# A change to a kernel

A Trainium2 kernel in Tile for eight cores. Each change is traced through the code before it is run; then its result is given, and at the end why.

## The inputs

From the reference program:

~~~python
D_MODEL = 1024
BATCH = 1
SEQ = 512
DEPTH = 2
ATT_HEADS = 8
ATT_HEAD_DIM = 64
ATT_ROPE_DIM = ATT_HEAD_DIM // 4
ATT_ROPE_THETA = 500000.0
DILATED_GROUPS = ((128, 1), (512, 4), (2048, 16))
RET_HEADS = 8
RET_QK_DIM = 64
RET_V_DIM = 2 * RET_QK_DIM
RET_THETA = 10000.0
RET_CHUNK = 128
D_FF = 4 * D_MODEL
PLE_DIM = 256
NORM_EPS = 1e-6
GN_EPS = 1e-5
MASK_VALUE = -1e30
ATT_W = ATT_HEADS * ATT_HEAD_DIM
RET_QK_W = RET_HEADS * RET_QK_DIM
RET_V_W = RET_HEADS * RET_V_DIM
IN_SPLITS = (ATT_W, ATT_W, ATT_W, RET_QK_W, RET_QK_W, RET_V_W, RET_V_W, D_MODEL, D_MODEL)
IN_WIDTH = sum(IN_SPLITS)
kernel_name = "hybrid_dilated_attn_retention_block"
_drawn_inputs = setup_float32
def setup_float32(seed: int = 0) -> dict:
    key = jax.random.key(0)
    ks = jax.random.split(key, 16)
    def dense(k, shape, fan_in):
        return jax.random.normal(k, shape, jnp.float32) * (fan_in ** -0.5)
    def gain(k):
        return 1.0 + 0.05 * jax.random.normal(k, (DEPTH, D_MODEL), jnp.float32)
    expo = 5.0 + jnp.arange(RET_HEADS, dtype=jnp.float32)
    base_logit = jnp.log(jnp.exp2(expo) - 1.0)
    ret_decay_logit = base_logit[None, None, :] + 0.1 * jax.random.normal(ks[10], (DEPTH, 2, RET_HEADS), jnp.float32)
    return {
        "x": jax.random.normal(ks[0], (BATCH, SEQ, D_MODEL), jnp.float32),
        "p": jax.random.normal(ks[1], (DEPTH, BATCH, SEQ, PLE_DIM), jnp.float32),
        "w_in": dense(ks[2], (DEPTH, D_MODEL, IN_WIDTH), D_MODEL),
        "w_att_out": dense(ks[3], (DEPTH, ATT_W, D_MODEL), ATT_W),
        "w_ret_out": dense(ks[4], (DEPTH, RET_V_W, D_MODEL), RET_V_W),
        "w_out": dense(ks[5], (DEPTH, D_MODEL, D_MODEL), D_MODEL),
        "w_mlp_up": dense(ks[6], (DEPTH, D_MODEL, D_FF), D_MODEL),
        "w_mlp_down": dense(ks[7], (DEPTH, D_FF, D_MODEL), D_FF),
        "w_ple_gate": dense(ks[8], (DEPTH, D_MODEL, D_MODEL), D_MODEL),
        "w_ple_proj": dense(ks[9], (DEPTH, PLE_DIM, D_MODEL), PLE_DIM),
        "ret_decay_logit": ret_decay_logit,
        "norm_mix_pre": gain(ks[11]),
        "norm_mix_post": gain(ks[12]),
        "norm_mlp_pre": gain(ks[13]),
        "norm_mlp_post": gain(ks[14]),
        "norm_ple": gain(ks[15]),
    }
def setup_float32(seed=0):
    import zlib
    import numpy as np
    out = dict(_drawn_inputs(seed))
    spreads = {}
    factors = {}
    for name, (base, spread) in spreads.items():
        noise = np.random.default_rng([zlib.crc32(name.encode()), seed]).standard_normal(out[name].shape)
        drawn = base * np.exp(spread * noise) if base else spread * noise
        out[name] = __import__('jax').numpy.asarray(drawn.astype(out[name].dtype))
    for name, factor in factors.items():
        out[name] = (out[name] * factor).astype(out[name].dtype)
    return out
def setup_inputs():
    return {k: jnp.asarray(v).astype(jnp.bfloat16) for k, v in setup_float32(0).items()}
~~~

## The kernel

This version passes the check below. Parts that the changes do not touch are left out, as marked.

~~~python
import numpy as np
import ml_dtypes
from concourse import mybir
import concourse.bass as bass
AF = mybir.ActivationFunctionType
ALU = mybir.AluOpType
BF = mybir.dt.bfloat16
F32 = mybir.dt.float32
AX = ("core_a", "core_b", "hbm")
NEPS, GEPS = 1e-6, 1e-5
L, S, D = 2, 512, 1024
def input_shard_spec():
    return {
        "x": (None, AX, None),
        "p": (None, None, AX, None),
        "w_mlp_up": (None, None, AX),
        "w_mlp_down": (None, AX, None),
        "ret_decay_logit": (None, None, AX),
    }
def _tables():
    pos = np.arange(S).reshape(8, 2, 32).transpose(1, 0, 2).reshape(-1).astype(np.float64)
    cosA = np.ones((128, S))
# ... lines 23 to 45 left out
    code = np.array([255, 0, 53, 84])[m]
# ... lines 47 to 50 left out
    bf = np.concatenate([np.eye(128), perm, sel.reshape(128, 64), np.tile(np.eye(32), (4, 4)) / D, cosA * sc_q, sinA * sc_q, cosA * sc_k, sinA * sc_k], 1)
    return bf.astype(ml_dtypes.bfloat16), code.astype(np.uint8)
def kernel(tc, ins, outs):
    nc = tc.nc
    G = [list(range(8))]
    V, A, T, PO = nc.vector, nc.scalar, nc.tensor, nc.gpsimd
# ... lines 57 to 62 left out
    with ExitStack() as es:
        cp = es.enter_context(tc.sbuf_pool(name="consts", bufs=1))
        wp = es.enter_context(tc.sbuf_pool(name="w", bufs=1))
# ... lines 66 to 70 left out
        ET = mybir.EngineType
        es.enter_context(tc.manual_schedule(engines={ET.PE, ET.Activation, ET.DVE, ET.SP, ET.Pool}))
        def load(o, i, eng=None):
            (eng or nc.sync).dma_start(out=o, in_=i)
        GR = range(2)
        xh = wp.tile([128, 512], BF, name="xh", tag="xh")
        for hf in range(2):
            load(xh[hf * 64:hf * 64 + 64, :], ins["x"][0, :, hf * 512:hf * 512 + 512], (nc.sync, A)[hf])
        cb = cp.tile([128, 2496], BF, name="cb")
        load(cb[:, 0:448], dbf[:, 0:448], A)
        pre = cp.tile([128, 2], F32, name="pre")
        V.memset(pre[:], 0.0)
        A.activation(out=pre[:], in_=pre[:], func=AF.Exp)
        lnm = cp.tile([128, 3, 384], F32, name="lnm")
# ... lines 85 to 87 left out
        nhalf = cp.tile([128, 4], F32, name="nhalf")
        V.memset(nhalf[:], -0.5)
        itab = cp.tile([128, 128], F32, name="itab")
        PO.iota(itab[:], pattern=[[1, 128]], base=128, channel_multiplier=-1, allow_small_or_imprecise_dtypes=True)
        dl = cp.tile([128, 4], BF, name="dl")
        load(dl[:], ins["ret_decay_logit"].rearrange("a b c -> (a b c)").unsqueeze(0).to_broadcast([128, 4]), PO)
        load(cb[:, 448:2496], dbf[:, 448:2496], PO)
        dtab = cp.tile([128, 800], F32, name="dtab")
        for q in range(4):
            PO.iota(dtab[32 * q:32 * q + 32], pattern=[[1, 800]], base=-288 - 64 * q, channel_multiplier=-1, allow_small_or_imprecise_dtypes=True)
        wz = cp.tile([128, 384], BF, name="wz")
        V.memset(wz[:], 0.0)
        m2 = cp.tile([128, 128], F32, name="m2")
        m4 = cp.tile([128, 128], F32, name="m4")
        mt = cp.tile([128, 128], F32, name="mt")
        def add_diag(o, a, b):
            V.tensor_scalar(out=mt[:], in0=itab[:], scalar1=o, scalar2=1.0 / D, op0=ALU.is_equal, op1=ALU.mult)
            V.tensor_tensor(out=a[:], in0=b[:], in1=mt[:], op=ALU.add)
        V.tensor_scalar(out=m2[:], in0=itab[:], scalar1=128.0, scalar2=1.0 / D, op0=ALU.is_equal, op1=ALU.mult)
        add_diag(64.0, m2, m2)
        add_diag(192.0, m2, m2)
        gate_t = cp.tile([1, 32], BF, name="gate_t")
        misc = pk.tile([128, 512], F32, name="misc")
        cnt = {"gate": 0, "stat": 0}
        def gate(t):
            i = cnt["gate"]
            cnt["gate"] += 1
            load(gate_t[0:1, i:i + 1], t)
        def warm(n):
            for _ in range(n):
                T.matmul(misc[:, 128:512], lhsT=wz[:, 0:128], rhs=wz[:], start=True, stop=True)
        gains = {}
        def load_gain(l, nm):
            t = wp.tile([128, 256], BF, name=f"g_{nm}", tag=f"g_{nm}")
            load(t[:], ins[nm][l].rearrange("(q n) -> q n", q=4).unsqueeze(1).to_broadcast([4, 32, 256]))
            gains[nm] = t
        W = {}
        WIN = ((0, 64, 0), (1536, 64, 64), (512, 64, 128), (2048, 64, 192), (1024, 64, 640), (2560, 128, 704),
               (3584, 128, 256), (4608, 256, 384))
        def win_tile():
            return wp.tile([128, 8, 832], BF, name="win", tag="win")
        def load_win(w, l, lo, hi):
            src = ins["w_in"][l]
            for base, wd, dst in WIN[lo:hi]:
                load(w[:, :, dst:dst + wd], src[:, bass.ds(pid * wd + base, wd)].rearrange("(k p) n -> p k n", p=128))
        def load_big(l, key, nm, kt, n, ch, order=None, new=True):
            if new:
                W[key] = wp.tile([128, kt, n], BF, name=key, tag={"wout": "wsq", "wgate": "wsq"}.get(key, key))
            w = W[key]
            src = ins[nm][l].rearrange("(k p) n -> p k n", p=128)
            for k in (order or range(0, kt, ch)):
                load(w[:, k:k + ch, :], src[:, k:k + ch, :])
        gh = wp.tile([128, 512], BF, name="gh", tag="gh")
# ... lines 141 to 144 left out
        def full():
            return pf.tile([128, 512], F32, name="mm", tag="mm")
        def half():
            return full()[:, 0:256]
        def means(s, n=1, m=None):
            i = cnt["stat"] % 32
            cnt["stat"] += 1
            ps = misc[:, 4 * i:4 * i + n]
            parts = s if isinstance(s, list) else [s]
            for k, x in enumerate(parts):
                T.matmul(ps, lhsT=(m or m4)[:], rhs=x, start=k == 0, stop=k == len(parts) - 1)
            return ps
        def small(nm, n=1):
            return sp.tile([128, n], F32, name=nm, tag=nm, bufs=4)
        def sq_sum(src, acc=None, scale=1.0):
            n = src.shape[-1]
            junk = sp.tile([128, 256], BF, name="junk", tag="junk", bufs=2)
            if acc is None:
                acc = small("ss")[:]
            A.activation(out=junk[:, 0:n], in_=src, func=AF.Square, scale=scale, accum_out=acc)
            return acc
        def powr(x, n=1):
            r = small("pw", 4)
            PO.tensor_tensor(out=r[:, 0:n], in0=x, in1=nhalf[:, 0:n], op=ALU.pow)
            return r
        def plus_eps(ps, n=1):
            x = small("rx", 2)
            V.tensor_scalar(out=x[:, 0:n], in0=ps, scalar1=NEPS, scalar2=None, op0=ALU.add)
            return x[:, 0:n]
        KO = (0, 2, 4, 6, 1, 3, 5, 7)
        JS = (slice(0, 128), slice(128, 256))
        def transpose_u(u, uT, j, eng):
            tp = pt.tile([128, 4, 32], BF, name="tp", tag="tp")
            T.transpose(tp[:].rearrange("p q r -> p (q r)"), u[:, JS[j]], ident)
            if eng is A:
                A.copy(out=uT[:, j], in_=tp[:])
            else:
                V.tensor_copy(out=uT[:, j], in_=tp[:])
        def utiles():
            return sp.tile([128, 256], BF, name="u", tag="u", bufs=4), sp.tile([128, 2, 4, 32], BF, name="uT", tag="uT", bufs=4)
        def views(uT):
            return [uT[:, j, q] for j in range(2) for q in range(4)]
        def gather2(srcs, dsts):
            with tc.collective(replica_groups=G, shared_outs=[d[:] for d in dsts], sems=len(dsts)) as cc:
                incs = []
                for s, t, d in zip(cc.sems, srcs, dsts):
                    incs.append(cc.remote_dma_broadcast_einops(d[:], t, remote_sem=s, repeat="R p f -> S p R f"))
                for s, d, i in zip(cc.sems, dsts, incs):
                    cc.wait_inc(s, i, acquire=[d[:]])
        class Exchange:
            def __init__(self, dsts):
                self.cm = tc.collective(replica_groups=G, shared_outs=[d[:] for d in dsts], sems=len(dsts))
                self.cc = self.cm.__enter__()
                self.i = 0
            def send(self, dst, src, **pattern):
                s = self.cc.sems[self.i]
                self.i += 1
                inc = self.cc.remote_dma_broadcast_einops(dst, src, remote_sem=s, **pattern)
                self.cc.wait_inc(s, inc, acquire=[dst])
            def close(self):
                self.cm.__exit__(None, None, None)
        def ua_tiles(g):
            return [ap.tile([128, 8, 128], BF, name=f"ua{g}{j}", tag=f"ua{g}{j}", bufs=2) for j in range(2)]
        def gather_u(X, uT, uas):
            for j in range(2):
                X.send(uas[j][:], uT[:, j].rearrange("p q r -> p (q r)"), repeat="R p f -> S p R f")
            return [u[:, :, 32 * q:32 * q + 32] for u in uas for q in range(4)]
        def row_mm(ps, lts, w, kks, order):
            for kk in kks:
                for q in range(4):
                    T.matmul(ps[32 * q:32 * q + 32, 0:256], lhsT=lts[kk], rhs=w[:, order[kk], 256 * q:256 * q + 256],
                             start=kk == 0, stop=kk == 7, tile_position=(0, 32 * q))
        def scaled_u(h, r, gain):
            u, uT = utiles()
            for j in range(2):
                V.scalar_tensor_tensor(out=u[:, JS[j]], in0=h[:, JS[j]], scalar=r, in1=gain[:, JS[j]], op0=ALU.mult, op1=ALU.mult)
            return u, uT
        warm(9)
        ssx = small("ss")
        xj = sp.tile([128, 512], BF, name="xj", tag="pe")
        A.activation(out=xj[:], in_=xh[:], func=AF.Square, accum_out=ssx[:])
        lg = cp.tile([128, 4], F32, name="lg")
        t0 = cp.tile([128, 4], F32, name="lg0")
        t1 = cp.tile([128, 4], F32, name="lg1")
        V.tensor_copy(out=lg[:], in_=dl[:])
        V.tensor_scalar(out=t0[:], in0=lg[:], scalar1=0.0, scalar2=None, op0=ALU.min)
        V.scalar_tensor_tensor(out=t1[:], in0=t0[:], scalar=2.0, in1=lg[:], op0=ALU.mult, op1=ALU.subtract)
        A.activation(out=t1[:], in_=t1[:], func=AF.Exp)
        xas = [ap.tile([128, 8, 128], BF, name=f"xa{i}", tag=("part00", "part01", "part10", "part11")[i]) for i in range(4)]
        X = Exchange(xas)
        rx = powr(plus_eps(means(ssx[:], 1, m2)))
        warm(3)
        K0 = (0, 4, 1, 5, 2, 6, 3, 7)
        xu = sp.tile([128, 512], BF, name="xu", tag="pe")
        xT = [ap.tile([128, 2, 64], BF, name=f"xT{i}", tag=("qT", "kT", "va", "vr")[i]) for i in range(4)]
        for a, b in ((0, 128), (128, 256), (256, 512)):
            V.scalar_tensor_tensor(out=xu[:, a:b], in0=xh[:, a:b], scalar=rx[:, 0:1], in1=gh[:, a:b], op0=ALU.mult, op1=ALU.mult)
        for i in range(4):
            tp = pt.tile([128, 2, 64], BF, name="tp", tag="tp")
            T.transpose(tp[:].rearrange("p h r -> p (h r)"), xu[:, i * 128:i * 128 + 128], ident)
            if i % 2:
                V.tensor_copy(out=xT[i][:], in_=tp[:])
            else:
                A.copy(out=xT[i][:], in_=tp[:])
        for i in range(4):
            X.send(xas[i][:], xT[i][:].rearrange("p k r -> p (k r)"), repeat="R p f -> S p R f")
        X.close()
        xvs = [x[:, :, 64 * j:64 * j + 64] for x in xas for j in range(2)]
        ua = [[x[:, :, 32 * g:32 * g + 32] for x in xvs] for g in GR]
        V.tensor_scalar(out=t1[:], in0=t1[:], scalar1=1.0, scalar2=None, op0=ALU.add)
        A.activation(out=t1[:], in_=t1[:], func=AF.Ln)
        gate(xT[3][0:1, 1, 0:1])
        code = sp.tile([128, 1152], mybir.dt.uint8, name="code", tag="sm")
        load(code[:], dff[:, :])
        load_win(win, 0, 4, 6)
        load_win(win, 0, 6, 7)
        load_win(win, 0, 7, 8)
        xb = [sp.tile([128, 256], BF, name=f"xb{g}", tag="u", bufs=4) for g in GR]
        for g in GR:
            load(xb[g][:], ins["x"][0, 32 * g:32 * g + 32].rearrange("r (q n) -> q r n", q=4))
        V.tensor_tensor(out=lg[:], in0=t0[:], in1=t1[:], op=ALU.subtract)
        nlg = cp.tile([128, 4], F32, name="nlg")
        V.tensor_scalar(out=nlg[:], in0=lg[:], scalar1=-1.0, scalar2=None, op0=ALU.mult)
        def decay(l):
            e = cp.tile([128, 800], F32, name=f"E{l}", tag="E")
            V.tensor_scalar(out=e[:], in0=dtab[:], scalar1=nlg[:, 2 * l + 1:2 * l + 2], scalar2=None, op0=ALU.mult)
            V.scalar_tensor_tensor(out=e[:], in0=dtab[:], scalar=lg[:, 2 * l:2 * l + 1], in1=e[:], op0=ALU.mult, op1=ALU.min)
            A.activation(out=e[:], in_=e[:], func=AF.Exp)
            return e
        def dist(tab, b):
            o = 288 - 256 * (b % 2) - 32 * (b // 2)
            return tab[:, o:o + 512].rearrange("p (c g r) -> p g c r", g=2, r=32)
        def gcr(t):
            return t.rearrange("p (g c r) -> p g c r", g=2, r=32)
        E = [decay(0)]
        V.tensor_copy(out=m4[:], in_=cb[:, 320:448])
        warm(5)
        COL = {"A": 0, "B": 128, "G": 256, "a": 384, "b": 512}
        def phase(win, ko=KO):
            return {
                "win": win, "ps": {}, "ko": ko,
                "x": [sp.tile([128, 512], BF, name="rp_x", tag="rp_x") for _ in range(2)],
                "qk": [ap.tile([128, 512], BF, name=nm, tag=nm) for nm in ("qT", "kT")],
                "va": ap.tile([128, 4, 2, 64], BF, name="va", tag="va"),
                "vr": ap.tile([128, 4, 128], BF, name="vr", tag="vr"),
                "sg": ap.tile([128, 512], F32, name="sg", tag="sg"),
                "sng": ap.tile([128, 8, 2, 64], BF, name="sng", tag="sng"),
            }
        def gs(g):
            return slice(256 * g, 256 * g + 256)
        def proj(P, nm, g, k0, k1):
            if k0 == 0:
                P["ps"][nm, g] = half()
            ps = P["ps"][nm, g]
            for kk in range(k0, k1):
                T.matmul(ps[:], lhsT=P["win"][:, P["ko"][kk], COL[nm]:COL[nm] + 128], rhs=ua[g][kk], start=kk == 0, stop=kk == 7)
        def ab_evac(P, i, g):
            A.copy(out=P["x"][i][:, gs(g)], in_=P["ps"]["AB"[i], g][:])
        def rope_mm(P, i, g):
            P["ps"]["s", i, g] = sw = half()
            T.matmul(sw[:], lhsT=perm, rhs=P["x"][i][:, gs(g)], start=True, stop=True)
        def rope_dve(P, i, g):
            x, sw = P["x"][i], P["ps"]["s", i, g]
            cos, sin = ((cosq, sinq), (cosk, sink))[i]
            a = sp.tile([128, 256], BF, name="rp_a", tag="rp_a")
            V.tensor_tensor(out=a[:], in0=x[:, gs(g)], in1=cos[:, gs(g)], op=ALU.mult)
            b = sp.tile([128, 256], BF, name="rp_b", tag="rp_b")
            V.tensor_tensor(out=b[:], in0=sw[:], in1=sin[:, gs(g)], op=ALU.mult)
            V.tensor_tensor(out=P["qk"][i][:, gs(g)], in0=a[:], in1=b[:], op=ALU.add)
        def vproj(P, g, hb, k0=0, k1=8):
            if hb == 0 and k0 == 0:
                P["ps"]["v", g] = full()[:, 0:384].rearrange("p (b n) -> p b n", b=2)
            for kk in range(k0, k1):
                for o in range(4):
                    T.matmul(P["ps"]["v", g][32 * o:32 * o + 32, hb], lhsT=ua[g][kk][:, 4 * hb + o, :], rhs=P["win"][:, P["ko"][kk], 640:832],
                             start=kk == 0, stop=kk == 7, tile_position=(0, 32 * o))
        def vevac(P, g):
            pv = P["ps"]["v", g]
            A.copy(out=P["vr"][:, 2 * g:2 * g + 2], in_=pv[:, :, 64:192])
            for dup in range(2):
                A.copy(out=P["va"][:, 2 * g:2 * g + 2, dup], in_=pv[:, :, 0:64])
        def g_act(P, g):
            P["ps"]["t", g] = tg = sp.tile([128, 256], F32, name="tgr", tag="tgr", bufs=3)
            A.activation(out=tg[:], in_=P["ps"]["G", g][:], func=AF.Tanh, scale=0.5)
        def g_dve(P, g):
            V.scalar_tensor_tensor(out=P["sg"][:, gs(g)], in0=P["ps"]["t", g][:], scalar=1.0, in1=P["ps"]["G", g][:], op0=ALU.add, op1=ALU.mult)
        def gab_act(P, i, g):
            A.activation(out=P["sng"][:, :, i, 32 * g:32 * g + 32], in_=P["ps"]["ab"[i], g][:].rearrange("p (s r) -> p s r", s=8), func=AF.Tanh, scale=0.5)
        P = phase(win, K0)
        for k0, k1 in ((0, 2), (2, 4), (4, 8)):
            for nm in "AB":
                for g in GR:
                    proj(P, nm, g, k0, k1)
        for i in range(2):
            for g in GR:
                ab_evac(P, i, g)
        load_big(0, "watt", "w_att_out", 4, 1024, 1)
        load_big(0, "wret", "w_ret_out", 8, 1024, 1)
        load_gain(0, "norm_mix_post")
        load_gain(0, "norm_mlp_pre")
        word = (0, 2, 4, 6, 1, 3, 5, 7)
        for l in range(L):
            last = l + 1 == L
            if l:
                gate(ua_gate)
                load_big(l, "wret", "w_ret_out", 8, 1024, 1)
                load_gain(l, "norm_mix_post")
                load_gain(l, "norm_mlp_pre")
            load_big(l, "wout", "w_out", 8, 1024, 1, order=word[:8 if l else 3])
            rope_mm(P, 0, 0)
            rope_dve(P, 0, 0)
            vproj(P, 0, 0)
            rope_mm(P, 1, 0)
            rope_dve(P, 1, 0)
            if not l:
                lnf = lnm[:].rearrange("p g n -> p (g n)")
                V.tensor_scalar(out=lnf, in0=code[:], scalar1=255.0, scalar2=-1e30, op0=ALU.is_equal, op1=ALU.mult)
                V.scalar_tensor_tensor(out=lnf, in0=code[:], scalar=float(np.log(2.0) / 53), in1=lnf, op0=ALU.mult, op1=ALU.add)
            vproj(P, 0, 1)
            vevac(P, 0)
            if l:
                proj(P, "A", 1, 0, 8)
                ab_evac(P, 0, 1)
                proj(P, "B", 1, 0, 8)
                ab_evac(P, 1, 1)
            rope_mm(P, 0, 1)
# ... lines 371 to 376 left out
            qT, kT = P["qk"]
            va, vr, sg, sng = P["va"], P["vr"], P["sg"], P["sng"]
            sna = ap.tile([128, 8, 64], BF, name="sna", tag="sna")
            snr = ap.tile([128, 8, 64], BF, name="snr", tag="snr")
            rca = ap.tile([128, 8, 64], BF, name="rca", tag="rca")
            rcr = ap.tile([128, 8, 64], BF, name="rcr", tag="rcr")
            rcg = ap.tile([128, 8, 2, 64], BF, name="rcg", tag="rcg")
            X = Exchange([rca, rcr, rcg])
            AT = [None] * 4
            dg, pes = [None] * 4, [None] * 4
            st = {}
            qps, rps, sms = {}, {}, {}
            def qk_mm(b):
                if b < 2:
                    qps[b] = full()
                    rps[b] = full()
                else:
                    rps[b] = full()
                    qps[b] = full()
                T.matmul(qps[b][:], lhsT=qT[0:64, b * 128:b * 128 + 128], rhs=kT[0:64, :], start=True, stop=True)
                T.matmul(rps[b][:], lhsT=kT[64:128, b * 128:b * 128 + 128], rhs=qT[64:128, :], start=True, stop=True)
            def mask_max(b):
                sm = sp.tile([128, 512], F32, name="sm", tag="sm")
                nmax = small("nmax")
                lo, g = 128 - 128 * (b % 2), 1 - b // 2
                V.tensor_tensor_reduce(out=sm[:].rearrange("p (g n) -> p g n", g=2), in0=qps[b][:].rearrange("p (g n) -> p g n", g=2),
                                       in1=lnm[:, g:g + 2, lo:lo + 256], scale=-1.0, scalar=3.0e38,
                                       op0=ALU.add, op1=ALU.min, accum_out=nmax[:])
                sms[b] = (sm, nmax)
            def expo(b):
                sm, nmax = sms[b]
                pe = sp.tile([128, 512], BF, name="pe", tag="pe")
                rs = small("rs")
                A.activation(out=pe[:], in_=sm[:], func=AF.Exp, scale=-1.0, bias=nmax[:], accum_out=rs[:])
                pes[b] = (pe, rs)
            def decay_mul(b):
                at = ap.tile([128, 512], BF, name="AT", tag="AT", bufs=4)
                V.tensor_tensor(out=gcr(at[:]), in0=gcr(rps[b][:]), in1=dist(E[l], b), op=ALU.mult)
                AT[b] = at
            def norm_diag(b, eng=PO):
                d = sp.tile([128, 128], BF, name="dg", tag="dg")
                ri = small("ri")
                V.reciprocal(out=ri[:], in_=pes[b][1][:])
                eng.tensor_scalar(out=d[:], in0=ident, scalar1=ri[:, 0:1], scalar2=None, op0=ALU.mult)
                dg[b] = d
            tps, PTs = {}, {}
            def probs_t(b):
                tp = pt.tile([128, 4, 128], F32, name="tp", tag="tp")
                for kb in range(4):
                    T.matmul(tp[:, kb], lhsT=pes[b][0][:, kb * 128:kb * 128 + 128], rhs=dg[b][:], start=True, stop=True)
                tps[b] = tp
            def probs_c(b):
                PT = sp.tile([128, 4, 128], BF, name="PT", tag="PT")
                A.copy(out=PT[:], in_=tps[b][:])
                PTs[b] = PT
            def pv_mm(b):
                if b == 0:
                    st["ops"] = full()
                ops = st["ops"]
                for kb in range(4):
                    T.matmul(ops[:, b * 128:b * 128 + 128], lhsT=va[:, kb].rearrange("p a b -> p (a b)"), rhs=PTs[b][:, kb], start=kb == 0, stop=kb == 3)
            yvs, grs, dgrs = [], [], []
            nb = sp.tile([128, 4], F32, name="nb", tag="nb")
            z = sp.tile([128, 4, 128], BF, name="z", tag="z", bufs=1)
            def ret_mm(p):
                yv = half()[:].rearrange("p (b e) -> p b e", b=2)
                yvs.append(yv)
                for b in range(2):
                    for jb in range(4):
                        T.matmul(yv[:, b], lhsT=AT[jb][:, (2 * p + b) * 128:(2 * p + b) * 128 + 128], rhs=vr[:, jb], start=jb == 0, stop=jb == 3)
            def ret_norm(p):
                bst = sp.tile([128, 2, 6], F32, name="st", tag="st")
                mv = sp.tile([128, 2, 2], F32, name="mv", tag="mv")
                for b in range(2):
                    V.bn_stats(out=bst[:, b], in_=yvs[p][:, b])
                for b in range(2):
                    V.bn_aggr(out=mv[:, b], in_=bst[:, b])
                gx = sp.tile([128, 2], F32, name="gx", tag="gx")
                V.tensor_scalar(out=gx[:], in0=mv[:, :, 1], scalar1=GEPS, scalar2=None, op0=ALU.add)
                gr = sp.tile([128, 2], BF, name="gr", tag="gr")
                PO.tensor_tensor(out=gr[:], in0=gx[:], in1=nhalf[:, 0:2], op=ALU.pow)
                V.tensor_scalar(out=nb[:, 2 * p:2 * p + 2], in0=mv[:, :, 0], scalar1=-1.0, scalar2=None, op0=ALU.mult)
                for b in range(2):
                    A.activation(out=z[:, 2 * p + b], in_=yvs[p][:, b], func=AF.Identity, bias=nb[:, 2 * p + b:2 * p + b + 1])
                grs.append(gr)
            def ret_diag(p):
                dgr = sp.tile([128, 2, 128], BF, name="dgr", tag="dgr")
                V.tensor_tensor(out=dgr[:], in0=ident.unsqueeze(1).to_broadcast([128, 2, 128]), in1=grs[p][:].unsqueeze(2).to_broadcast([128, 2, 128]), op=ALU.mult)
                dgrs.append(dgr)
            qk_mm(0)
            mask_max(0)
            expo(0)
            decay_mul(0)
            qk_mm(1)
            decay_mul(1)
            mask_max(1)
            expo(1)
            proj(P, "G", 0, 0, 8)
            g_act(P, 0)
            qk_mm(2)
            decay_mul(2)
            norm_diag(0)
            g_dve(P, 0)
            qk_mm(3)
            decay_mul(3)
            norm_diag(1)
            proj(P, "G", 1, 0, 8)
            mask_max(2)
            expo(2)
            mask_max(3)
            probs_t(0)
            probs_c(0)
            g_act(P, 1)
            expo(3)
            g_dve(P, 1)
            ret_mm(0)
            ret_mm(1)
            probs_t(1)
            probs_c(1)
            norm_diag(2, V)
            ret_norm(0)
            norm_diag(3, V)
            ret_norm(1)
            proj(P, "a", 0, 0, 8)
            pv_mm(0)
            probs_t(2)
            probs_c(2)
            pv_mm(1)
            gab_act(P, 0, 0)
            proj(P, "a", 1, 0, 4)
            probs_t(3)
            probs_c(3)
            pv_mm(2)
            proj(P, "a", 1, 4, 8)
            gab_act(P, 0, 1)
            ret_diag(0)
            ret_diag(1)
            zt = pt.tile([128, 4, 128], F32, name="tp", tag="tp")
            pv_mm(3)
            for g in GR:
                A.activation(out=sna[:, :, 32 * g:32 * g + 32], in_=st["ops"][:, gs(g)].rearrange("p (c r) -> p c r", r=32), func=AF.Copy, scale=0.5)
            for b in range(4):
                T.matmul(zt[:, b], lhsT=z[:, b], rhs=dgrs[b // 2][:, b % 2], start=True, stop=True)
            for g in GR:
                V.scalar_tensor_tensor(out=snr[:, :, 32 * g:32 * g + 32], in0=zt[:, 2 * g:2 * g + 2].rearrange("p b (c r) -> p (b c) r", r=32), scalar=0.25,
                                       in1=sg[:, gs(g)].rearrange("p (c r) -> p c r", r=32), op0=ALU.mult, op1=ALU.mult)
            for g in GR:
                proj(P, "b", g, 0, 8)
                gab_act(P, 1, g)
            warm(3)
            X.send(rca[:], sna[:], rearrange="R p S f -> S p R f")
            X.send(rcr[:], snr[:], rearrange="R p S f -> S p R f")
            X.send(rcg[:].rearrange("p s a r -> p s (a r)"), sng[:].rearrange("p s a r -> p s (a r)"), rearrange="R p S f -> S p R f")
            X.close()
            uas = [ua_tiles(g) for g in GR]
            X = Exchange(uas[0] + uas[1])
            gate(snr[0:1, 0, 0:1])
            if not l:
                load_big(l, "wout", "w_out", 8, 1024, 1, order=word[3:], new=False)
            load_big(l, "wproj", "w_ple_proj", 2, 1024, 1)
            pb = wp.tile([64, 256], BF, name="pb", tag="pb")
            load(pb[:], ins["p"][l, 0])
            load_big(l, "wup", "w_mlp_up", 8, 512, 2)
            load_gain(l, "norm_mlp_post")
            load_gain(l, "norm_ple")
            if not l:
                h = []
                for g in GR:
                    hx = ap.tile([128, 256], F32, name=f"h{g}", tag=f"h{g}", bufs=2)
# ... lines 546 to 548 left out
            ak = sp.tile([128, 4, 64], BF, name="ak", tag="ak")
            rv = rca[:].rearrange("p (t o) r -> p t o r", o=2)
            V.tensor_copy(out=ak[0:64], in_=rv[0:64, :, 0])
            V.tensor_copy(out=ak[64:128], in_=rv[64:128, :, 1])
# ... lines 553 to 560 left out
            for i in range(2):
                pbv = half()[:].rearrange("p (c r) -> p c r", c=4)
                pbvs.append(pbv)
                for kk in range(4):
                    ct = 2 * kk + i
                    for t in range(8):
                        T.matmul(pbv[:, kk], lhsT=W["wret"][:, t, ct * 128:ct * 128 + 128], rhs=rcr[:, t, :], start=t == 0, stop=t == 7)
            g12 = sp.tile([128, 256], F32, name="g12", tag="g12", bufs=1)
            hg = [sp.tile([128, 256], F32, name=f"hg{g}", tag=f"hg{g}", bufs=1) for g in GR]
            V.tensor_tensor(out=g12[:], in0=g1[:], in1=g2[:], op=ALU.mult)
            for g in GR:
                V.tensor_tensor(out=hg[g][:], in0=h[g][:], in1=g2[:], op=ALU.mult)
            for i in range(2):
                gt = rcg[:, :, i, :]
                mA = sp.tile([128, 4, 64], F32, name="mA", tag="mA")
                mB = sp.tile([128, 4, 64], F32, name="mB", tag="hp")
                mT = sp.tile([128, 4, 64], BF, name=f"mT{i}", tag=f"mT{i}")
                V.scalar_tensor_tensor(out=mA[:], in0=gt[:, 0:4], scalar=1.0, in1=pavs[i], op0=ALU.add, op1=ALU.mult)
                V.scalar_tensor_tensor(out=mB[:], in0=gt[:, 4:8], scalar=1.0, in1=pbvs[i], op0=ALU.add, op1=ALU.mult)
                V.tensor_tensor(out=mT[:], in0=mA[:], in1=mB[:], op=ALU.add)
                mTs.append(mT)
            mk = [[mTs[i][:, kk, 32 * g:32 * g + 32] for i in range(2) for kk in range(4)] for g in GR]
            ys = [full(), full()]
            MO = (0, 2, 4, 6, 1, 3, 5, 7)
            row_mm(ys[0], mk[0], W["wout"], range(0, 4), MO)
            row_mm(ys[1], mk[1], W["wout"], range(0, 4), MO)
            row_mm(ys[0], mk[0], W["wout"], range(4, 8), MO)
            row_mm(ys[1], mk[1], W["wout"], range(4, 8), MO)
            ss, t2_, t1_, r = [], [], [], []
            for g in GR:
                ss.append(sq_sum(ys[g][:, 0:256]))
                t = sp.tile([128, 256], F32, name="t2", tag="t2")
                V.tensor_tensor(out=t[:], in0=ys[g][:, 0:256], in1=g12[:], op=ALU.mult)
                t2_.append(t)
            for g in GR:
                warm(2)
                r.append(powr(plus_eps(means(ss[g]))))
                t = sp.tile([128, 256], F32, name="t1", tag="t1")
                V.tensor_tensor(out=t[:], in0=ys[g][:, 0:256], in1=g1[:], op=ALU.mult)
                t1_.append(t)
            warm(3)
            ua2 = []
            for g in GR:
                if g:
                    warm(2)
                u, uT = utiles()
                for j in range(2):
                    V.scalar_tensor_tensor(out=u[:, JS[j]], in0=t2_[g][:, JS[j]], scalar=r[g][:, 0:1], in1=hg[g][:, JS[j]], op0=ALU.mult, op1=ALU.add)
                transpose_u(u, uT, 0, A)
                transpose_u(u, uT, 1, A)
                ua2.append(gather_u(X, uT, uas[g]))
            X.close()
            gate(uT[0:1, 1, 3, 0:1])
            load_big(l, "wdn", "w_mlp_down", 4, 1024, 1)
            load_big(l, "wgate", "w_ple_gate", 8, 1024, 1)
            hn = []
            q4s = sp.tile([128, 4], F32, name="q4s", tag="q4s")
            for g in GR:
                t = ap.tile([128, 256], F32, name=f"h{g}", tag=f"h{g}", bufs=2)
                V.scalar_tensor_tensor(out=t[:], in0=t1_[g][:], scalar=r[g][:, 0:1], in1=h[g][:], op0=ALU.mult, op1=ALU.add)
                hn.append(t)
                sq_sum(t[:], q4s[:, g:g + 1])
            h = hn
            tp = pt.tile([128, 2, 64], BF, name="tp", tag="tp")
            for j in range(2):
                T.transpose(tp[:, j], pb[:, j * 128:j * 128 + 128], ident[0:64, 0:64])
            pT = sp.tile([128, 2, 64], BF, name="pT", tag="pT")
            V.tensor_copy(out=pT[:], in_=tp[:])
            plp = full()
            for g in GR:
                for k in range(2):
                    for q in range(4):
                        T.matmul(plp[32 * q:32 * q + 32, gs(g)], lhsT=pT[:, k, 32 * g:32 * g + 32], rhs=W["wproj"][:, k, 256 * q:256 * q + 256],
                                 start=k == 0, stop=k == 1, tile_position=(0, 32 * q))
            for g in GR:
                sq_sum(plp[:, gs(g)], q4s[:, 2 + g:3 + g])
            warm(6)
            if not last:
                E.append(decay(l + 1))
            hT = []
            def hT_make(g):
                t = sp.tile([128, 2, 4, 32], BF, name=f"hT{g}", tag=f"hT{g}", bufs=1)
                transpose_u(h16[g], t, 0, A)
                transpose_u(h16[g], t, 1, A)
                hT.append(views(t))
            hid = [ap.tile([128, 4, 256], BF, name=f"hid{g}", tag=f"hid{g}") for g in GR]
            part = [[ap.tile([128, 2, 512], BF, name=f"part{g}{hf}", tag=f"part{g}{hf}") for hf in range(2)] for g in GR]
            rsd = [[ap.tile([128, n, 512], BF, name=f"rsd{g}{i}", tag=f"rsd{g}{i}") for i, n in enumerate((2, 1, 1))] for g in GR]
            pss = {}
            def up(g, j, ft):
                if j == 0:
                    pss[g, ft] = half()
                for kk in range(4 * j, 4 * j + 4):
                    T.matmul(pss[g, ft][:], lhsT=W["wup"][:, KO[kk], ft * 128:ft * 128 + 128],
                             rhs=ua2[g][kk].rearrange("p s (b a) -> p b s a", b=2), start=kk == 0, stop=kk == 7)
            def relu2(g, ft):
                rl = sp.tile([128, 256], BF, name="rl", tag="rl", bufs=3)
                A.activation(out=rl[:], in_=pss[g, ft][:], func=AF.Relu)
                V.tensor_tensor(out=hid[g][:, ft], in0=rl[:], in1=rl[:], op=ALU.mult)
            def down(ps, g, hf, rb, fts, c=None):
                lo = 512 * hf + (256 * c if c else 0)
                n = 512 if c is None else 256
                for ft in fts:
                    T.matmul(ps[:, 0:n], lhsT=hid[g][:, ft, rb * 128:rb * 128 + 128], rhs=W["wdn"][:, ft, lo:lo + n], start=ft == 0, stop=ft == 3)
            def evac(eng, g, hf, rb, ps, c=None):
                o = part[g][hf][:, rb] if c is None else part[g][hf][:, rb, gs(c)]
                i = ps[:] if c is None else ps[:, 0:256]
                if eng is A:
                    A.copy(out=o, in_=i)
                else:
                    V.tensor_copy(out=o, in_=i)
            def rs_send(g, sel_):
                srcs = (part[g][0][:], part[g][1][:, 0:1], part[g][1][:, 1:2])
                for i in sel_:
                    X.send(rsd[g][i][:], srcs[i], rearrange="R (S a) b n -> S (R a) b n")
            def rs_sum(g, hf, dst=None):
                dst = dst or ys[g]
                for rb in range(2):
                    src = rsd[g][0][:, rb] if hf == 0 else rsd[g][1 + rb][:, 0]
                    for c in range(2):
                        q = 2 * hf + c
                        T.matmul(dst[32 * q:32 * q + 32, 0:256], lhsT=sel[:, rb], rhs=src[:, gs(c)], start=rb == 0, stop=rb == 1, tile_position=(0, 32 * q))
            if last:
                uas = [[wp.tile([128, n, 256], BF, name=f"oa{g}", tag=t)[:, 0:8]] for g, (n, t) in enumerate(((16, "watt"), (32, "wret")))]
            else:
                uas = [ua_tiles(g) for g in GR]
            X = Exchange(rsd[0] + rsd[1] + uas[0] + uas[1])
# ... lines 688 to 690 left out
            x2 = sp.tile([128, 4], F32, name="x2", tag="x2")
            e2 = sp.tile([128, 2], F32, name="e2", tag="e2")
            x24 = sp.tile([128, 2], F32, name="x24", tag="x24")
# ... lines 694 to 697 left out
            x24 = sp.tile([128, 2], F32, name="x24", tag="x24")
            V.tensor_scalar(out=x24[:], in0=x2[:, 0:2], scalar1=4.0, scalar2=None, op0=ALU.mult)
            h16 = []
            for g in GR:
                t = sp.tile([128, 256], BF, name="u", tag="u", bufs=4)
# ... lines 703 to 705 left out
            for g in GR:
                t = ap.tile([128, 256], F32, name=f"pl{g}", tag=f"pl{g}")
# ... lines 708 to 712 left out
            for g in GR:
                t = sp.tile([128, 256], F32, name=f"hpl{g}", tag=f"hg{g}", bufs=1)
# ... lines 715 to 751 left out
            def gate_h(g):
                ps = full()
                row_mm(ps, hT[g], W["wgate"], range(8), KO)
                t = sp.tile([128, 256], F32, name="g1s", tag="t1")
                A.copy(out=t[:], in_=ps[:, 0:256])
                g1s[g] = t
            def ple_t(g, yq=None):
                s3[g] = sp.tile([128, 4], F32, name="s3", tag="s3")
                tbs[g], tTs[g] = utiles()
                for j in range(2):
                    V.tensor_tensor(out=tbs[g][:, JS[j]], in0=ys[g][:, JS[j]], in1=gm[:, JS[j]], op=ALU.mult)
                sq_sum((yq or ys[g])[:, 0:256], s3[g][:, 0:1])
                jk = sp.tile([128, 256], F32, name="jk", tag="t2")
                V.tensor_tensor_reduce(out=jk[:], in0=h[g][:], in1=tbs[g][:], scale=8.0, scalar=0.0, op0=ALU.mult, op1=ALU.add, accum_out=s3[g][:, 1:2])
                sq_sum(tbs[g][:], s3[g][:, 2:3], 2.0)
            def ple_tT(g):
                transpose_u(tbs[g], tTs[g], 0, A)
                transpose_u(tbs[g], tTs[g], 1, V if g == 0 else A)
            sm4 = {}
            def ple_s1(g):
                st4 = means(s3[g][:, 0:3], 3)
                s4 = sp.tile([128, 4], F32, name="s4", tag="s4")
                V.tensor_copy(out=s4[:, 0:3], in_=st4)
                xs_ = small("xs_")
                V.tensor_scalar(out=xs_[:], in0=s4[:, 0:1], scalar1=e2[:, g:g + 1], scalar2=None, op0=ALU.add)
                s_[g] = powr(xs_[:])
                xr = small("xr")
                V.reciprocal(out=xr[:], in_=xs_[:])
                V.scalar_tensor_tensor(out=xr[:], in0=s4[:, 2:3], scalar=xr[:, 0:1], in1=x24[:, g:g + 1], op0=ALU.mult, op1=ALU.add)
                sm4[g] = (s4, xr)
            def ple_s2(g):
                s4, xr = sm4[g]
                xa = small("xa")
                V.scalar_tensor_tensor(out=xa[:], in0=s4[:, 1:2], scalar=s_[g][:, 0:1], in1=xr[:], op0=ALU.mult, op1=ALU.add)
                V.tensor_scalar(out=xa[:], in0=xa[:], scalar1=4 * NEPS, scalar2=None, op0=ALU.max)
                rr[g] = powr(xa[:])
            def ple_g(g, kks):
                if kks[0] == 0:
                    gps[g] = half()
                row_mm(gps[g], views(tTs[g]), W["wgate"], kks, KO)
            tgs = {}
            def ple_f1(g):
                tgs[g] = tg = sp.tile([128, 256], F32, name="tg", tag="tgr", bufs=3)
                hps[g] = sp.tile([128, 256], F32, name="hp", tag="hp")
                for c in JS:
                    V.scalar_tensor_tensor(out=g1s[g][:, c], in0=gps[g][:, c], scalar=s_[g][:, 0:1], in1=g1s[g][:, c], op0=ALU.mult, op1=ALU.add)
                    A.activation(out=tg[:, c], in_=g1s[g][:, c], func=AF.Tanh, scale=rr[g][:, 0:1])
                V.scalar_tensor_tensor(out=hps[g][:], in0=tbs[g][:], scalar=s_[g][:, 0:1], in1=hpl[g][:], op0=ALU.mult, op1=ALU.add)
            def ple_f2(g, i):
                if i == 0:
                    if last:
                        hb[g] = ap.tile([128, 256], BF, name=f"hb{g}")
                    else:
                        h[g] = ap.tile([128, 256], F32, name=f"h{g}", tag=f"h{g}", bufs=2)
                        ss[g] = []
                c, t, tg = JS[i], (hb if last else h)[g], tgs[g]
                V.tensor_tensor(out=tg[:, c], in0=tg[:, c], in1=pl[g][:, c], op=ALU.mult)
                V.tensor_tensor(out=t[:, c], in0=tg[:, c], in1=hps[g][:, c], op=ALU.add)
                if not last:
                    ss[g].append(sq_sum(t[:, c]))
            def out_rows(g):
                oa = uas[g][0]
                X.send(oa, hb[g][:], repeat="R p f -> S p R f")
                for q in range(4):
                    load(out[0].rearrange("(s g r) n -> r g s n", s=8, g=2)[:, g, :, 256 * q:256 * q + 256], oa[32 * q:32 * q + 32], (nc.sync, A)[q % 2] if g else nc.sync)
            rn = {}
            def next_r(g):
                if not last:
                    rn[g] = powr(plus_eps(means(ss[g])))
            uTs = {}
            def next_u(g):
                if last:
                    out_rows(g)
                    return
                u, uT = scaled_u(h[g], rn[g][:, 0:1], gains["norm_mix_pre"])
                transpose_u(u, uT, 0, A)
                transpose_u(u, uT, 1, A)
                uTs[g] = uT
                ua[g] = gather_u(X, uT, uas[g])
# ... lines 831 to 847 left out
            if not last:
                gate(part[1][1][0:1, 1, 0:1])
                load_win(win, l + 1, 6, 8)
                load_big(l + 1, "watt", "w_att_out", 4, 1024, 1)
                P = phase(win)
            gate_h(0)
            ys[1] = full()
            yq = full()
            for hf in range(2):
                for t in (ys[1], yq):
                    rs_sum(1, hf, t)
            ple_t(1, yq)
            ple_g(0, range(8))
            ple_tT(1)
            ple_f1(0)
            ple_s1(1)
            gate_h(1)
            ple_f2(0, 0)
            ple_s2(1)
            ple_f2(0, 1)
            next_r(0)
            ple_g(1, range(8))
            next_u(0)
            ple_f1(1)
            for i in range(2):
                ple_f2(1, i)
            if not last:
                proj(P, "A", 0, 0, 4)
                next_r(1)
                proj(P, "A", 0, 4, 8)
                proj(P, "B", 0, 0, 4)
                next_u(1)
                ua_gate = uTs[1][0:1, 1, 3, 0:1]
                proj(P, "B", 0, 4, 8)
                ab_evac(P, 0, 0)
                ab_evac(P, 1, 0)
            else:
                next_u(1)
            X.close()
~~~

## The check

Each version is built for the chip and then run in the instruction-level simulator with its race detector on. The run must end, and the outputs must be finite and agree with the reference within bounds. A version can fail by a data race, a semaphore race, a deadlock, NaN or inf, wrong values, a read of memory that it has not written, or a refusal by the build. The simulator fills memory that was never written with NaN and refuses most reads of bytes that still belong to an earlier tile. Tile gives a tile its slot at its first write; tiles of one tag take their slots in the order in which the code first writes them, while other ready work may be reordered; a deadlock over slots is found when the kernel is built.

## Change 1, to the kernel above

~~~diff
--- before.py
+++ after.py
@@ -276,6 +276,11 @@
             return tab[:, o:o + 512].rearrange("p (c g r) -> p g c r", g=2, r=32)
         def gcr(t):
             return t.rearrange("p (g c r) -> p g c r", g=2, r=32)
+        lnf = lnm[:].rearrange("p g n -> p (g n)")
+        lnt = wp.tile([128, 2048], F32, name="lnt", tag="wdn")[:, 0:1152]
+        PO.tensor_scalar(out=lnt, in0=code[:], scalar1=255.0, scalar2=-1e30, op0=ALU.is_equal, op1=ALU.mult)
+        PO.tensor_scalar(out=lnf, in0=code[:], scalar1=float(np.log(2.0) / 53), scalar2=None, op0=ALU.mult)
+        PO.tensor_tensor(out=lnf, in0=lnf, in1=lnt, op=ALU.add)
         E = [decay(0)]
         V.tensor_copy(out=m4[:], in_=cb[:, 320:448])
         warm(5)
@@ -288,7 +293,7 @@
                 "va": ap.tile([128, 4, 2, 64], BF, name="va", tag="va"),
                 "vr": ap.tile([128, 4, 128], BF, name="vr", tag="vr"),
                 "sg": ap.tile([128, 512], F32, name="sg", tag="sg"),
-                "sng": ap.tile([128, 8, 2, 64], BF, name="sng", tag="sng"),
+                "sng": [ap.tile([128, 8, 64], BF, name=f"sng{i}", tag=f"sng{i}") for i in range(2)],
             }
         def gs(g):
             return slice(256 * g, 256 * g + 256)
@@ -329,7 +334,8 @@
         def g_dve(P, g):
             V.scalar_tensor_tensor(out=P["sg"][:, gs(g)], in0=P["ps"]["t", g][:], scalar=1.0, in1=P["ps"]["G", g][:], op0=ALU.add, op1=ALU.mult)
         def gab_act(P, i, g):
-            A.activation(out=P["sng"][:, :, i, 32 * g:32 * g + 32], in_=P["ps"]["ab"[i], g][:].rearrange("p (s r) -> p s r", s=8), func=AF.Tanh, scale=0.5)
+            A.activation(out=P["sng"][i][:, :, 32 * g:32 * g + 32], in_=P["ps"]["ab"[i], g][:].rearrange("p (s r) -> p s r", s=8), func=AF.Tanh, scale=0.5)
+        early = set()
         P = phase(win, K0)
         for k0, k1 in ((0, 2), (2, 4), (4, 8)):
             for nm in "AB":
@@ -350,16 +356,12 @@
                 load_big(l, "wret", "w_ret_out", 8, 1024, 1)
                 load_gain(l, "norm_mix_post")
                 load_gain(l, "norm_mlp_pre")
-            load_big(l, "wout", "w_out", 8, 1024, 1, order=word[:8 if l else 3])
+            load_big(l, "wout", "w_out", 8, 1024, 1, order=word)
             rope_mm(P, 0, 0)
             rope_dve(P, 0, 0)
             vproj(P, 0, 0)
             rope_mm(P, 1, 0)
             rope_dve(P, 1, 0)
-            if not l:
-                lnf = lnm[:].rearrange("p g n -> p (g n)")
-                V.tensor_scalar(out=lnf, in0=code[:], scalar1=255.0, scalar2=-1e30, op0=ALU.is_equal, op1=ALU.mult)
-                V.scalar_tensor_tensor(out=lnf, in0=code[:], scalar=float(np.log(2.0) / 53), in1=lnf, op0=ALU.mult, op1=ALU.add)
             vproj(P, 0, 1)
             vevac(P, 0)
             if l:
@@ -380,8 +382,8 @@
             snr = ap.tile([128, 8, 64], BF, name="snr", tag="snr")
             rca = ap.tile([128, 8, 64], BF, name="rca", tag="rca")
             rcr = ap.tile([128, 8, 64], BF, name="rcr", tag="rcr")
-            rcg = ap.tile([128, 8, 2, 64], BF, name="rcg", tag="rcg")
-            X = Exchange([rca, rcr, rcg])
+            rcg = [ap.tile([128, 8, 64], BF, name=f"rcg{i}", tag=f"rcg{i}") for i in range(2)]
+            X = Exchange([rca, rcr] + rcg)
             AT = [None] * 4
             dg, pes = [None] * 4, [None] * 4
             st = {}
@@ -463,6 +465,14 @@
                 dgr = sp.tile([128, 2, 128], BF, name="dgr", tag="dgr")
                 V.tensor_tensor(out=dgr[:], in0=ident.unsqueeze(1).to_broadcast([128, 2, 128]), in1=grs[p][:].unsqueeze(2).to_broadcast([128, 2, 128]), op=ALU.mult)
                 dgrs.append(dgr)
+            def fill(nm, g):
+                if (nm, g) in early:
+                    return
+                proj(P, nm, g, 0, 8)
+                if nm == "G":
+                    g_act(P, g)
+                else:
+                    gab_act(P, "ab".index(nm), g)
             qk_mm(0)
             mask_max(0)
             expo(0)
@@ -470,69 +480,65 @@
             qk_mm(1)
             decay_mul(1)
             mask_max(1)
+            if l:
+                fill("a", 0)
+            else:
+                fill("G", 0)
             expo(1)
-            proj(P, "G", 0, 0, 8)
-            g_act(P, 0)
+            norm_diag(0)
             qk_mm(2)
             decay_mul(2)
-            norm_diag(0)
-            g_dve(P, 0)
             qk_mm(3)
             decay_mul(3)
+            if not l:
+                g_dve(P, 0)
+            probs_t(0)
+            probs_c(0)
             norm_diag(1)
             proj(P, "G", 1, 0, 8)
             mask_max(2)
             expo(2)
             mask_max(3)
-            probs_t(0)
-            probs_c(0)
-            g_act(P, 1)
             expo(3)
-            g_dve(P, 1)
             ret_mm(0)
             ret_mm(1)
             probs_t(1)
             probs_c(1)
             norm_diag(2, V)
-            ret_norm(0)
-            norm_diag(3, V)
-            ret_norm(1)
-            proj(P, "a", 0, 0, 8)
+            g_act(P, 1)
             pv_mm(0)
             probs_t(2)
             probs_c(2)
-            pv_mm(1)
-            gab_act(P, 0, 0)
-            proj(P, "a", 1, 0, 4)
+            ret_norm(0)
+            norm_diag(3, V)
+            fill("a", 0) if not l else fill("a", 1)
             probs_t(3)
             probs_c(3)
+            pv_mm(1)
+            ret_norm(1)
+            g_dve(P, 1)
+            fill("a", 1) if not l else fill("b", 0)
             pv_mm(2)
-            proj(P, "a", 1, 4, 8)
-            gab_act(P, 0, 1)
+            pv_mm(3)
+            for g in GR:
+                A.activation(out=sna[:, :, 32 * g:32 * g + 32], in_=st["ops"][:, gs(g)].rearrange("p (c r) -> p c r", r=32), func=AF.Copy, scale=0.5)
             ret_diag(0)
             ret_diag(1)
+            fill("b", 0) if not l else None
             zt = pt.tile([128, 4, 128], F32, name="tp", tag="tp")
-            pv_mm(3)
-            for g in GR:
-                A.activation(out=sna[:, :, 32 * g:32 * g + 32], in_=st["ops"][:, gs(g)].rearrange("p (c r) -> p c r", r=32), func=AF.Copy, scale=0.5)
             for b in range(4):
                 T.matmul(zt[:, b], lhsT=z[:, b], rhs=dgrs[b // 2][:, b % 2], start=True, stop=True)
             for g in GR:
                 V.scalar_tensor_tensor(out=snr[:, :, 32 * g:32 * g + 32], in0=zt[:, 2 * g:2 * g + 2].rearrange("p b (c r) -> p (b c) r", r=32), scalar=0.25,
                                        in1=sg[:, gs(g)].rearrange("p (c r) -> p c r", r=32), op0=ALU.mult, op1=ALU.mult)
-            for g in GR:
-                proj(P, "b", g, 0, 8)
-                gab_act(P, 1, g)
+            fill("b", 1)
             warm(3)
-            X.send(rca[:], sna[:], rearrange="R p S f -> S p R f")
-            X.send(rcr[:], snr[:], rearrange="R p S f -> S p R f")
-            X.send(rcg[:].rearrange("p s a r -> p s (a r)"), sng[:].rearrange("p s a r -> p s (a r)"), rearrange="R p S f -> S p R f")
+            for d_, s_ in ((rcg[0], sng[0]), (rca, sna), (rcr, snr), (rcg[1], sng[1])):
+                X.send(d_[:], s_[:], rearrange="R p S f -> S p R f")
             X.close()
             uas = [ua_tiles(g) for g in GR]
             X = Exchange(uas[0] + uas[1])
-            gate(snr[0:1, 0, 0:1])
-            if not l:
-                load_big(l, "wout", "w_out", 8, 1024, 1, order=word[3:], new=False)
+            gate(sng[1][0:1, 7, 32:33])
             load_big(l, "wproj", "w_ple_proj", 2, 1024, 1)
             pb = wp.tile([64, 256], BF, name="pb", tag="pb")
             load(pb[:], ins["p"][l, 0])
@@ -571,7 +577,7 @@
             for g in GR:
                 V.tensor_tensor(out=hg[g][:], in0=h[g][:], in1=g2[:], op=ALU.mult)
             for i in range(2):
-                gt = rcg[:, :, i, :]
+                gt = rcg[i]
                 mA = sp.tile([128, 4, 64], F32, name="mA", tag="mA")
                 mB = sp.tile([128, 4, 64], F32, name="mB", tag="hp")
                 mT = sp.tile([128, 4, 64], BF, name=f"mT{i}", tag=f"mT{i}")
~~~

### Trace

1. Hunks in order.
 - `lnm` construction moves from DVE inside the loop to three Pool operations before `decay(0)`. A scratch `lnt` takes wp tag `wdn`.
 - `sng` becomes two [128,8,64] tiles (tags `sng0`, `sng1`), and `gab_act` writes `P["sng"][i]`.
 - A new empty set `early` is added.
 - All eight `wout` chunks load at the loop top, and the DVE `lnf` lines go.
 - `rcg` becomes two tiles, so the exchange has four semaphores.
 - A new `fill(nm, g)` performs the projection and its activation.
 - The attention sequence is reordered, some of it by `l`.
 - Sends become four, the gate reads `sng[1]`, and the later `wout` load goes.
 - `gt = rcg[i]`.

2. Is `lnt` sized and ordered correctly? [128,2048] F32 is 8192 bytes per partition, and `wdn` at 4 x 1024 bf16 is also 8192. Columns 0:1152 match `code` [128,1152] and `lnm` at 3*384 = 1152. `code` is created and loaded above this point. The first real `wdn` load comes much later in layer 0, after the Pool add that reads `lnt`, so the slot is released first. The arithmetic is the same: code 255 contributes -1e30 plus 255*ln2/53, and other codes contribute code*ln2/53. The operands are SBUF, which Pool may access, and Tile places the Pool-to-Pool waits through `lnf`. This closes; the first reader is `mask_max(0)`, later in program order.

3. Does the earlier full `wout` load collide? The `word` order covers 0,2,4,6,1,3,5,7, each with `ch`=1, so all eight k rows are written. In layer 0 `wsq` has no earlier tile; `wgate` is loaded later. In layer 1 the old expression was already `word[:8]`. The removed `new=False` call only filled chunks now loaded, so nothing is missing here.

4. Do the split gates keep their bytes? Each pair is 2 x 8*64*2 = 2048 bytes, equal to the former 8*2*64*2. `gab_act(P, i, g)` writes [:, :, 0:32] and [:, :, 32:64] of `sng[i]`. The four sends move `sng[0]`, `sna`, `snr`, `sng[1]`, and `send` takes semaphores 0..3 in turn from `sems=len(dsts)` = 4, each waited with its own increment. The reader's `gt[:, 0:4]` is [128,4,64], the same shape as `pavs[i]`. The gate reads `sng[1][0:1, 7, 32:33]`, written by b with g=1. These close, provided each fill runs.

5. Which fills run, layer by layer? `early` is never added to in any printed line, so `fill` never returns early.
 - Layer 0: `fill("G", 0)`, printed `proj(P, "G", 1, 0, 8)` with `g_act(P, 1)`, then a0, a1, b0, b1. All six projections are present, with `g_dve(P, 0)` under `if not l` and `g_dve(P, 1)` after.
 - Layer 1: `if l: fill("a", 0)` replaces G0. Then come G1, `fill("a", 1)`, `fill("b", 0)`, `fill("b", 1)`. The a and b gates are complete, but no G with g=0 appears, and `if not l: g_dve(P, 0)` is skipped.

6. Does the reordering jam PSUM slots? The `pf` depth is in a left-out line. Layer 0 first writes are q0 r0 q1 r1 G0 r2 q2 r3 q3 G1 yv0 yv1 ops a0 a1 b0 b1. As an example take five slots. r2 takes q0's after `mask_max(0)`; q3 takes r1's after `decay_mul(1)`; G1 takes r2's after `decay_mul(2)`, which stands before it; yv0 takes r3's; a0 takes q3's after `mask_max(3)`; a1, b0 and b1 take slots whose releases are written before them. No wait points at a later PE instruction. In layer 1 a0 replaces G0 and is released by `gab_act`. For the transposes with a PT depth of two, `probs_c(3)` needs `pv_mm(1)`, which follows `probs_t(3)` on PE but needs only PT1. No cycle appears at that depth.

7. What consumes the missing half in layer 1? `P = phase(win)` at the end of layer 0 makes a new `sg` tile, [128,512] F32. Its only printed writer is `g_dve`, which writes `P["sg"][:, gs(g)]`. In layer 1 only g=1 runs, covering columns 256:512. The reader is unconditional: `for g in GR:` with `in1=sg[:, gs(g)]` in the `snr` instruction. Trip g=0 reads columns 0:256 of the layer-1 tile, which no printed line wrote.

8. Could an unseen line write that half? Lines 371 to 376 follow `rope_mm(P, 0, 1)` and are untouched. The passing version printed the G0 projection, `g_act` and `g_dve` for both layers in the attention region, so there the half had its writer in lines this diff made layer-0 only. Lines 831 to 847 stand before `P = phase(win)`, so they cannot reach the new dictionary by that name. The printed code after `phase` projects only A and B. `early` staying empty agrees: no advance work is registered. The suspicion holds.

9. What does the read meet? The new `sg` tile gets its slot at its first write, by `g_dve(P, 1)`. With one buffer, columns 0:256 still carry layer 0's tile, and the simulator refuses that read. With a second buffer they were never written. Both are a read of memory without its own data; only a lenient second case would show up as NaN first. No engine reordering supplies a writer.

10. Remaining places: `pv_mm(3)` follows `probs_c(3)`, and `sna` now stands right after `pv_mm(3)`. `zt` follows both `ret_diag` calls. `norm_diag(0)` follows `expo(0)`, whose sum it reads. These orders are sound.

11. Weighing: the moved table, the split tiles and the slot rotation show no fault. The missing G0 work in layer 1 is certain on every schedule. The forecast is a refused read of `sg[:, 0:256]` by the `snr` instruction of layer 1, with NaN as the lesser possibility and wrong values behind it.

Verdict before the run: it reads memory that it has not written, or goes out of bounds (chance of passing: 4 in 100).

### Result

The version read memory that it had not written, or went out of bounds.

~~~text
concourse.bass_interp.WorkerFailure: Worker process crashed during simulation: 1 (exit code 1), 2 (exit code 1), 3 (exit code 1), 4 (exit code 1), 5 (exit code 1), 6 (exit code 1), 7 (exit code 1), 8 (exit code 1)
Worker 1 raised RuntimeError: Attempt to read data for sbuf tensor sg_1364 (id: 223) accessed memory that's potentially conflicting with
- sg_258 (line 295, id: 49)
(The other workers' errors are in this exception's `raised`, and on stderr.)
~~~

## Trying a fix

Steps 5, 7 and 9 found this fault. `sg_1364` is layer 1's gate tile, and `sg_258` is layer 0's tile, whose bytes still fill columns 0:256. Layer 1 needs G0's projection, `g_act` and `g_dve` back, because `early` supplies none; the `a` fill may stay early.

~~~diff
--- before.py
+++ after.py
@@ -483,6 +483,5 @@
             if l:
                 fill("a", 0)
-            else:
-                fill("G", 0)
+            fill("G", 0)
             expo(1)
             norm_diag(0)
@@ -491,6 +490,5 @@
             qk_mm(3)
             decay_mul(3)
-            if not l:
-                g_dve(P, 0)
+            g_dve(P, 0)
             probs_t(0)
             probs_c(0)
~~~

Both halves of `sg` are now written in each layer before `snr` reads them. The risk is one more `mm` tile in layer 1. With five slots, G0 takes q0's after `mask_max(0)`, and G1 takes r2's after `decay_mul(2)`; every release stands before its taker. Layer 0 already asks as much of the slots. A fault hidden later in layer 1 remains possible, but a pass is likely. Chance of passing: 88 in 100.

The patched version passed the check.

The run confirms that both halves of `sg` are written in each layer and that the added `mm` tile brings no deadlock; the patched version was not run on a chip. The patch cures the fault. It gives up layer 1's attention region without G0, and `early` stays empty, so its test in `fill` has no effect. The two edits ran together, so neither is proven alone. The forecast's five slots are an assumption about a left-out line.

## Why change 1 failed

A tile made anew for each layer needs, ahead of its reads, a writer for every column that the layer reads; Tile orders accesses and supplies no missing write. Before the change, `proj(P, "G", 0, 0, 8)`, `g_act(P, 0)` and `g_dve(P, 0)` stood without a condition in the layer loop.

By the code, a chip would be harmed too: layer 1's retention output would take whatever bytes stood in that half, likely layer 0's gate, with no error raised. Not run.

The trace in hindsight. The forecast was right. Steps 5 and 7 decided it. The result settles step 9's doubt: the bytes were refused as an earlier tile's, so the read did not meet unowned memory.

Step 6 assumed five PSUM slots and a PT depth of two, since the pool lines are left out. The failing version's build reached simulation, so no slot deadlock was found in it; the patched version, with G0 back in layer 1, passed as well.

Step 8 reasoned about lines 371 to 376 and 831 to 847 without seeing them; the message agrees that none wrote that half. Step 6 has a wrong detail: for b of 2 and 3 `qk_mm` makes the `rps` tile first, but its first matmul writes `qps[b]`, and Tile gives a slot at the first write, so the order is q2 r2 q3 r3. With five slots in layer 0, q2 then takes q0's; still no wait points at a later PE instruction, so the step's conclusion stands.

To carry over. When a change puts a condition on a write, list for each layer or branch the writer of every part of each tile that is still read there. Where the missing work is meant to be done elsewhere, as the `early` set suggests here, check that the code really does it.
